# A change to a kernel

A Trainium2 kernel in Tile. Each change is traced through the code before it is run; then its result is given, and at the end why.

## The inputs

From the reference program:

~~~python
D_MODEL = 1024
BATCH = 1
SEQ = 1024
DEPTH = 2
DEC_BATCH = 8
DEC_SEQ = 4
PAST_LEN = 8192
PAGE_SIZE = 128
N_EVEN = (DEPTH + 1) // 2
N_ODD = DEPTH // 2
A_WIDTH = D_MODEL // 2
A_GROUP = 16
A_GROUPS = A_WIDTH // A_GROUP
A_STATE = 64
S5_MIN_STEP = 1e-3
S5_MAX_STEP = 1e-1
B_WIDTH = D_MODEL // 2
B_EXPAND = 128
B_HEADS = B_WIDTH // B_EXPAND
B_KDIM = B_EXPAND
B_VDIM = B_WIDTH // B_HEADS
B_CHUNK = 16
EVEN_SPLITS = tuple(int(s) for s in np.cumsum([A_WIDTH, A_WIDTH, B_WIDTH, B_WIDTH, B_WIDTH]))
EVEN_IN = 2 * A_WIDTH + 4 * B_WIDTH
C_HEAD = 64
C_HEADS = D_MODEL // C_HEAD
C_DECAY_LORA = max(32, int(round(1.8 * D_MODEL ** 0.5 / 32)) * 32)
C_AAA_LORA = max(32, int(round(1.8 * D_MODEL ** 0.5 / 32)) * 32)
C_MV_LORA = max(32, int(round(1.3 * D_MODEL ** 0.5 / 32)) * 32)
C_GATE_LORA = max(32, int(round(0.6 * D_MODEL ** 0.8 / 32)) * 32)
C_VRES_LAYERS = max(N_ODD - 1, 0)
DECAY_SCALE = math.exp(-0.5)
RMS_EPS = 1e-6
GN_EPS = 64e-5
~~~

The reference program's inputs, by name, type and shape:

~~~text
x_prompt: float32 [1, 1024, 1024]
x_sample: float32 [8, 4, 1024]
state_ssm_re: float32 [1, 8, 32, 64]
state_ssm_im: float32 [1, 8, 32, 64]
state_hgrn: float32 [1, 8, 4, 128, 128]
state_wkv: float32 [1, 8, 16, 64, 64]
state_shift: float32 [1, 8, 1024]
norm_w: float32 [2, 1024]
final_norm_w: float32 [1024]
even_w_in: float32 [1, 1024, 3072]
even_w_out: float32 [1, 1024, 1024]
ssm_lambda_re: float32 [1, 32, 64]
ssm_lambda_im: float32 [1, 32, 64]
ssm_log_step: float32 [1, 32]
ssm_b_re: float32 [1, 32, 64, 16]
ssm_b_im: float32 [1, 32, 64, 16]
ssm_c_re: float32 [1, 32, 16, 64]
ssm_c_im: float32 [1, 32, 16, 64]
ssm_d: float32 [1, 32, 16]
ssm_glu_w: float32 [1, 512, 512]
ssm_glu_b: float32 [1, 512]
hgrn_lower_bounds: float32 [1, 512]
hgrn_norm_w: float32 [1, 128]
rw_mix: float32 [1, 6, 1024]
rw_w_rkvz: float32 [1, 4, 1024, 1024]
rw_w0: float32 [1, 1024]
rw_w1: float32 [1, 1024, 64]
rw_w2: float32 [1, 64, 1024]
rw_a0: float32 [1, 1024]
rw_a1: float32 [1, 1024, 64]
rw_a2: float32 [1, 64, 1024]
rw_v0: float32 [0, 1024]
rw_v1: float32 [0, 1024, 32]
rw_v2: float32 [0, 32, 1024]
rw_g1: float32 [1, 1024, 160]
rw_g2: float32 [1, 160, 1024]
rw_k_k: float32 [1, 1024]
rw_k_a: float32 [1, 1024]
rw_r_k: float32 [1, 16, 64]
rw_ln_w: float32 [1, 1024]
rw_ln_b: float32 [1, 1024]
rw_w_o: float32 [1, 1024, 1024]
~~~

## The kernel

This version passes the check below. Parts that the changes do not touch are left out, as marked.

~~~python
import math
from contextlib import ExitStack
from functools import partial
import concourse.bass as bass
import concourse.tile as tile
from concourse import mybir
from concourse.masks import make_identity
F32 = mybir.dt.float32
F32R = mybir.dt.float32r
U32 = mybir.dt.uint32
I32 = mybir.dt.int32
AF = mybir.ActivationFunctionType
ALU = mybir.AluOpType
PSUM = bass.MemoryType.PSUM
D = 1024
SEQ = 1024
NB, NS = 8, 4
NT = SEQ + NB * NS
KT = D // 128
CH = 352
NCH = 3
UN = 2
HALF = ((0, 512, ((0, 512),)), (512, 544, ((0, 272), (272, 272))))
# ... lines 24 to 28 left out
class Builder:
    def __init__(self, tc, I, O, dbg=None):
        self.tc, self.nc, self.I, self.O = tc, tc.nc, I, O
# ... lines 32 to 37 stand in the diff
        self.rate0 = (1.2, 1.2, 1.0)
        self.wcount, self.wpool = 0, 0
        self.nzr, self.nbk, self.nxh = 5, 4, 9
    def dump(self, name, src, idx=None):
        if name in self.dbg:
            dst = self.dbg[name]
            if idx is not None:
                dst = dst[idx]
            self.nc.sync.dma_start(dst, src)
    def dma(self, out, in_):
        self.nc.sync.dma_start(out, in_)
# ... lines 49 to 51 left out
    def evac(self, out, in_, cols, bias_to=None):
        ca, cd = 110 + 0.83 * cols, 80 + 1.04 * cols
        if bias_to == "act" or (bias_to is None and self.load["act"] + ca <= self.load["dve"] + cd):
            self.load["act"] += ca
            return self.nc.scalar.activation(out, in_, AF.Copy)
        self.load["dve"] += cd
        return self.nc.vector.tensor_copy(out, in_)
    def split(self, hi, lo, x, lo_pool=False):
        self.nc.scalar.activation(hi, x, AF.Copy)
        e = self.nc.gpsimd if lo_pool else self.nc.vector
        e.tensor_tensor(out=lo, in0=x, in1=hi.bitcast(F32), op=ALU.subtract)
    def constants(self):
# ... lines 64 to 66 left out
        self.ones = cp.tile([128, 128], F32, name="ones")
        nc.vector.memset(self.ones, 1.0)
        self.eps = cp.tile([128, 1], F32, name="eps")
# ... lines 70 to 77 left out
    def rstd_rows(self, ss, n):
        nc = self.nc
        nc.scalar.activation(ss, ss, AF.Sqrt, bias=self.eps[:n], scale=1.0 / D)
        nc.vector.reciprocal(out=ss, in_=ss)
# ... lines 82 to 85 left out
        ps = self.pq.tile([128, 128], F32, tag="xs", name="bc", bufs=3)
# ... lines 87 to 89 left out
        nc, I, V = self.nc, self.I, self.nc.vector
        c0, n, cuts = HALF[hf]
# ... lines 92 to 98 left out
            ss = xp.tile([128, 2], F32, tag="ss", name="ss", bufs=2)
# ... lines 100 to 108 left out
            ps = self.pq.tile([128, KT, 32], F32, tag="xs", name="tx", bufs=3)
# ... lines 110 to 113 left out
        xs = []
        for k in range(KT):
            x = self.xx.tile([128, 554], F32, tag="xn", name="x", bufs=8)
# ... lines 117 to 134 left out
        c0, n, cuts = HALF[hf]
        xs = []
        for k in range(KT):
            x = self.xx.tile([128, 554], F32, tag="xn", name="x", bufs=8)
# ... lines 139 to 141 left out
    def proj_in(self, hf, xs, order):
        nc = self.nc
        W = self.I["even_w_in"][0]
        c0, n, cuts = HALF[hf]
# ... lines 146 to 149 left out
            def out(ps, q0, q):
                if kind in (1, 2, 5):
                    self.load["act"] += 400
                    nc.scalar.activation(ev[:, q0:q0 + q], ps, AF.Silu)
                else:
                    self.evac(ev[:, q0:q0 + q], ps, q)
# ... lines 156 to 165 left out
        G = self.nc.gpsimd
# ... lines 167 to 177 left out
        nc, I = self.nc, self.I
        T = lambda name, *sh: sp.tile([128, *sh], F32, name=name)
# ... lines 180 to 188 left out
            ps = self.pq.tile([128, 32], F32, tag="xs", name="lps", bufs=3)
# ... lines 190 to 193 left out
        V, G = nc.vector, nc.gpsimd
        V.tensor_scalar(out=lr, in0=lr, scalar1=-1e-4, scalar2=None, op0=ALU.min)
        ls = T("ls", 32)
        self.dma(ls[:1], I["ssm_log_step"])
        ps = self.pq.tile([128, 32], F32, tag="xs", name="lps", bufs=3)
        nc.tensor.matmul(ps, self.ones[:1, :], ls[:1, :], start=True, stop=True)
        step, lrs, ang, rn, r = T("step", 32), T("lrs", 32), T("ang", 32), T("rn", 32), T("r", 32)
        en, er, ep, ek = T("en", 32), T("er", 32), T("ep", 32), sp.tile([128, 32], I32, name="ek")
# ... lines 202 to 222 left out
        V.tensor_tensor(out=lrs, in0=lr, in1=step, op=ALU.mult)
        V.tensor_tensor(out=ang, in0=li, in1=step, op=ALU.mult)
# ... lines 225 to 227 left out
        V.tensor_scalar(out=lrs, in0=lrs, scalar1=8.0, scalar2=None, op0=ALU.mult)
# ... lines 229 to 232 left out
        V.tensor_scalar(out=r, in0=r, scalar1=3.1415925, scalar2=-3.1415925, op0=ALU.min, op1=ALU.max)
        sn, hs, cs = T("sn", 32), T("hs", 32), T("cs", 32)
        nc.scalar.activation(sn, r, AF.Sin)
        nc.scalar.activation(hs, r, AF.Sin, scale=0.5)
        V.tensor_tensor(out=cs, in0=hs, in1=hs, op=ALU.mult)
        V.tensor_scalar(out=cs, in0=cs, scalar1=-2.0, scalar2=1.0, op0=ALU.mult, op1=ALU.add)
# ... lines 239 to 252 left out
        V.tensor_tensor(out=pr[:, :, 1], in0=mag, in1=cs, op=ALU.mult)
        V.tensor_tensor(out=pi[:, :, 1], in0=mag, in1=sn, op=ALU.mult)
# ... lines 255 to 261 left out
        V.tensor_tensor(out=den, in0=lr, in1=lr, op=ALU.mult)
        V.tensor_tensor(out=nr, in0=li, in1=li, op=ALU.mult)
        V.tensor_tensor(out=den, in0=den, in1=nr, op=ALU.add)
        V.reciprocal(out=den, in_=den)
        V.tensor_scalar(out=nr, in0=pr[:, :, 1], scalar1=1.0, scalar2=None, op0=ALU.subtract)
        nli = T("nli", 32)
        V.tensor_scalar(out=nli, in0=li, scalar1=-1.0, scalar2=None, op0=ALU.mult)
        cmul(V, cr, ci, (nr, pi[:, :, 1]), (lr, nli))
        V.tensor_tensor(out=cr, in0=cr, in1=den, op=ALU.mult)
        V.tensor_tensor(out=ci, in0=ci, in1=den, op=ALU.mult)
# ... lines 272 to 278 left out
        V.tensor_scalar(out=self.xi, in0=self.xi, scalar1=sgn, scalar2=-1.0, op0=ALU.mult, op1=ALU.mult)
        self.gr, self.gi = K("gr", 32, 9), K("gi", 32, 9)
        V.tensor_scalar(out=self.gr, in0=pr, scalar1=sgn, scalar2=None, op0=ALU.mult)
        V.tensor_scalar(out=self.gi, in0=pi, scalar1=-1.0, scalar2=None, op0=ALU.mult)
        self.a4r, self.a4i = K("a4r", 32), K("a4i", 32)
        V.tensor_copy(self.a4r, pr[:, :, 4])
        V.tensor_scalar(out=self.a4i, in0=pi[:, :, 4], scalar1=sgn, scalar2=-1.0, op0=ALU.mult, op1=ALU.mult)
        V.tensor_scalar(out=sn, in0=sn, scalar1=sgn, scalar2=None, op0=ALU.mult)
# ... lines 287 to 321 left out
                st = sp.tile([128, 128], F32, tag="st", name="st", bufs=2)
                for c, nm in ((0, x), (64, y)):
                    self.dma(st[:, c:c + 64], I[f"state_ssm_{nm}"][0, 4 * q:4 * q + 4].rearrange("b g p -> (b g) p"))
                ps = self.pq.tile([128, 128], F32, tag="xs", name="hps", bufs=3)
# ... lines 326 to 331 left out
        nc, I = self.nc, self.I
        V, G = nc.vector, nc.gpsimd
        g0 = 8 * m + 4 * e
        gs = slice(g0, g0 + 4)
        T = lambda name, *sh, bufs=1, dt=F32: sp.tile([128, *sh], dt, tag=name, name=name, bufs=bufs)
        PS = lambda *sh: self.pq.tile([128, *sh], F32, tag="xs", name="xs", bufs=3)
# ... lines 338 to 359 left out
        ps = PS(4, 128)
# ... lines 361 to 367 left out
        ps = PS(4, 128)
# ... lines 369 to 373 left out
        V.tensor_tensor(out=dd[:16], in0=self.ident[:16, :16].unsqueeze(1).broadcast_to([16, 4, 16]),
                        in1=self.dT[:16, gs].unsqueeze(2).broadcast_to([16, 4, 16]), op=ALU.mult)
        V.tensor_tensor(out=KK[:16, :, 0:16], in0=KK[:16, :, 0:16], in1=dd[:16], op=ALU.add)
# ... lines 377 to 405 left out
        G.tensor_tensor(out=r1, in0=r1, in1=r2, op=ALU.add)
        Ht = T("Ht", 4, 128)
        V.tensor_tensor_scan(out=f2(Ht), data0=f2(dec), data1=f2(r1), initial=0.0, op0=ALU.mult, op1=ALU.add)
        m1, m2, ms = T("r1", 4, 128), T("r2", 4, 128), T("tb", 4, 128)
        G.tensor_tensor(out=m2, in0=Ht, in1=sinn, op=ALU.mult)
        V.tensor_tensor(out=m1, in0=Ht, in1=cosn, op=ALU.mult)
# ... lines 412 to 416 left out
        V.tensor_tensor(out=HP[:, :, 1:128], in0=m1[:, :, 0:127], in1=ms[:, :, 0:127], op=ALU.add)
        V.tensor_tensor(out=self.fin[:, gs].unsqueeze(2), in0=m1[:, :, 127:128], in1=ms[:, :, 127:128], op=ALU.add)
        sf, sg = self.sfin[:, :, gs], T("sg", NB, 4)
        bc = lambda t: t[:, gs].unsqueeze(1).broadcast_to([128, NB, 4])
        V.tensor_tensor(out=sf, in0=self.h0[:, :, gs], in1=bc(self.a4r), op=ALU.mult)
        V.tensor_tensor(out=sg, in0=self.h0s[:, :, gs], in1=bc(self.a4i), op=ALU.mult)
        V.tensor_tensor(out=sf, in0=sf, in1=sg, op=ALU.add)
        V.tensor_tensor(out=sf, in0=sf, in1=sinc[:].rearrange("p g b -> p b g"), op=ALU.add)
# ... lines 425 to 438 left out
        ps = self.pq.tile([128, 128], F32, tag="xs", name="fps", bufs=3)
        nc.tensor.transpose(ps[:32], self.fin, self.ident)
        ft = sp.tile([128, 128], F32, tag="st", name="st", bufs=2)
# ... lines 442 to 445 left out
            ps = self.pq.tile([128, 128], F32, tag="xs", name="fps", bufs=3)
            nc.tensor.transpose(ps, self.sfin[:, 4 * q:4 * q + 4, :].rearrange("p b g -> p (b g)"), self.ident)
            ft = sp.tile([128, 128], F32, tag="st", name="st", bufs=2)
# ... lines 449 to 452 left out
        nc, G, V = self.nc, self.nc.gpsimd, self.nc.vector
        K = lambda name, *sh, dt=F32: kp.tile([128, *sh], dt, name=name)
        f = K("cauf", 128)
        G.affine_select(out=f, in_=self.ones, pattern=[[1, 128]], compare_op=ALU.is_ge, fill=0.0, base=0,
                        channel_multiplier=-1)
# ... lines 458 to 460 left out
        G.affine_select(out=self.bm[:32], in_=self.ones[:32, :NB], pattern=[[-NS, NB]], compare_op=ALU.is_ge, fill=0.0,
                        base=0, channel_multiplier=1)
# ... lines 463 to 481 left out
    def hgrn_head(self, sp, hf, h):
# ... lines 483 to 486 left out
        W = lambda name, bufs=1: T(name, 544, bufs=bufs)[:, :n]
# ... lines 488 to 652 left out
    def heads_out(self, hf, gp):
        c0, n, cuts = HALF[hf]
# ... lines 655 to 658 left out
    def proj_out(self, hf):
        nc, V = self.nc, self.nc.vector
        c0, n, cuts = HALF[hf]
        heads, glus = self.heads[hf], self.glus[hf]
        for m in range(KT):
# ... lines 664 to 671 left out
            parts = [([x[:, 4:8] for x in w], heads), ([x[:, 0:4] for x in w], glus)]
# ... lines 673 to 683 left out
    def PS(self, *sh, tag="t"):
        return self.pq.tile([128, *sh], F32, tag=tag, name=tag, bufs=self.banks[tag])
    def weights2(self, src, nk, m=128, name="w"):
        with self.tc.high_priority():
            wh = self.wp.tile([128, nk, m], F32R, tag="wh", name=f"{name}h", bufs=2)
            wl = self.wp.tile([128, nk, m], F32R, tag="wl", name=f"{name}l", bufs=2)
            for k in range(0, nk, 4):
                ws = self.wp.tile([128, 4, m], F32, tag="ws", name=f"{name}s", bufs=2)
                if isinstance(src, tuple):
                    for i, x in enumerate(src):
                        self.dma(ws[64 * i:64 * i + 64], x[:, 128 * k:128 * k + 512].rearrange("p (k m) -> p k m", m=m))
                else:
                    self.dma(ws, src.rearrange("(k p) m -> p k m", p=128)[:, k:k + 4])
                self.wcount += 1
                self.split(wh[:, k:k + 4], wl[:, k:k + 4], ws, lo_pool=self.wcount % 8 < self.wpool)
        return wh, wl
    def stage(self, tag, *sh, dt=F32):
# ... lines 701 to 714 stand in the diff
        T = lambda tag, *sh, bufs=1: self.ev.tile([128, *sh], F32, tag=tag, name=tag, bufs=bufs)
        acc, rs = temp(), temp()
        if hf:
            hs = T("mt", 288, bufs=2)[:, 0:256].rearrange("p (k t) -> p k t", t=32)
            self.xn = []
            for k in range(KT):
                self.dma(hs[:, k], self.h1_d[k][:, SEQ:NT])
                x = self.xx.tile([128, 554], F32, tag="xn", name="xn", bufs=8)
                self.dma(x[:, 1:513], self.h1_d[k][:, c0:c0 + 512])
                self.xn.append(x)
        for k, x in enumerate(self.xn):
            sq = temp()
            A.activation(sq[:, 0:512], x[:, 1:513], AF.Square)
            if hf:
                A.activation(sq[:, 512:544], hs[:, k], AF.Square)
# ... lines 730 to 784 left out
    def pair(self, n):
        return [self.xx.tile([128, 544], F32R, tag=t, name=t, bufs=self.nxh) for t in ("xh", "xl")]
    def cut(self, t, n, m=128):
        h, l = self.pair(n)
        self.split(h[:m, :n], l[:m, :n], t[:m, :n])
        return h, l
    def mixed(self, hf, m):
        V, A = self.nc.vector, self.nc.scalar
        c0, n, cuts = HALF[hf]
        xs = []
        with self.tc.high_priority():
            for k, x in enumerate(self.xn):
                j = m * KT + k
                c, o = self.mix[:, j:j + 1], self.omix[:, j:j + 1]
# ... lines 799 to 805 stand in the diff
                    if hf and p0:
                        smp = x[:, 513:553].rearrange("p (b t) -> p b t", t=NS + 1)
                        s3 = lambda t: t[:, 256:288].rearrange("p (b t) -> p b t", t=NS)
# ... lines 809 to 815 stand in the diff
        with self.tc.high_priority():
            T = lambda tag: self.wp.tile([128, KT, 128], F32R, tag=tag, name=tag, bufs=2)
            plain, scaled = (T("wh"), T("wl")), (T("wh"), T("wl"))
            for k in range(0, KT, 4):
                ws, wm = (self.wp.tile([128, 4, 128], F32, tag="ws", name="ws", bufs=2) for i in range(2))
                for i, (nm, m) in enumerate(names):
                    cs = slice(64 * i, 64 * i + 64)
                    self.dma(ws[:, :, cs], self.I[f"rw_{nm}1"][0].rearrange("(k p) m -> p k m", p=128)[:, k:k + 4])
                    j = m * KT + k
                    self.nc.gpsimd.tensor_tensor(out=wm[:, :, cs], in0=ws[:, :, cs], op=ALU.mult,
                                                 in1=self.mix[:, j:j + 4].unsqueeze(2).broadcast_to([128, 4, 64]))
                for (h, l), x in ((plain, ws), (scaled, wm)):
                    self.split(h[:, k:k + 4], l[:, k:k + 4], x)
        return plain, scaled
    def plain(self, hf):
        V, A, G = self.nc.vector, self.nc.scalar, self.nc.gpsimd
        c0, n, cuts = HALF[hf]
        xs = []
# ... lines 834 to 844 left out
    def difference(self, hf):
        V, A, G = self.nc.vector, self.nc.scalar, self.nc.gpsimd
        c0, n, cuts = HALF[hf]
        xs = []
# ... lines 849 to 863 left out
    def second(self, t):
        src = self.I["rw_g2"][0, :, 128 * t:128 * t + 128]
        T = lambda tag, dt: self.gp.tile([128, 2, 128], dt, tag=tag, name=tag, bufs=1 if dt == F32 else 2)
        with self.tc.high_priority():
            ws, wh, wl = T("w2s", F32), T("w2h", F32R), T("w2l", F32R)
# ... lines 869 to 875 left out
    def product(self, ps, w, x, c0, n, first, last):
        (wh, wl), (xh, xl) = w, x
        cs = slice(c0, c0 + n)
        self.nc.tensor.matmul(ps, wh, xh[:, cs], start=first, stop=False)
        self.nc.tensor.matmul(ps, wh, xl[:, cs], start=False, stop=False)
        self.nc.tensor.matmul(ps, wl, xh[:, cs], start=False, stop=last)
    def evt(self, name="ev"):
        return self.ev.tile([128, 544], F32, tag="ev", name=name, bufs=3)
    def l1_first(self, hf):
        nc, I, V, A = self.nc, self.I, self.nc.vector, self.nc.scalar
        c0, n, cuts = HALF[hf]
        cs = slice(c0, c0 + n)
        lo = self.evt("lora")
        parts = self.lora_weights((("w", 1), ("a", 4)))
        xs = self.plain(hf), self.difference(hf)
        def first(ps, q0, q):
            A.activation(lo[0:64, q0:q0 + q], ps[0:64], AF.Tanh)
            A.activation(lo[64:128, q0:q0 + q], ps[64:128], AF.Copy)
        self.dense2(list(zip(parts, xs)), cuts, first)
        yield
        wa = self.cut(lo, n)
        later = []
        for j, m, dst, name in ((0, 0, self.r_d, "r"), (1, 2, self.k_d, "k"), (2, 3, self.v_d, "v")):
            xs = self.mixed(hf, m)
# ... lines 900 to 906 stand in the diff
                if later:
                    later.pop(0)()
                if name == "k":
                    self.key_sums(hf, t, ev[:, :n])
# ... lines 911 to 913 left out
                if name == "v" and hf:
                    self.made["v"] += 1
                yield
# ... lines 917 to 928 stand in the diff
    def rwkv_ready(self, hf, b):
        got = []
        def step(p):
            if got:
                self.rwkv_mask(hf, *got.pop())
            if p < 4:
                got.append(self.rwkv_pre(hf, 4 * b + p))
            else:
                self.rwkv_inverse(hf, b)
                self.made["x"] += 1
        return [partial(step, p) for p in range(5)]
    def l1_gate(self, hf):
        nc, I, V, A = self.nc, self.I, self.nc.vector, self.nc.scalar
        c0, n, cuts = HALF[hf]
        xs = self.mixed(hf, 5)
        gs = []
# ... lines 945 to 959 left out
        for t in range(KT):
            ms = slice(128 * t, 128 * t + 128)
            w = self.weights2(I["rw_w_rkvz"][0, 3, :, ms], KT)
            ev = self.evt()
            self.dense2([(w, xs)], cuts, lambda ps, q0, q: A.activation(ev[:, q0:q0 + q], ps, AF.Silu))
            wh, wl = self.second(t)
# ... lines 966 to 1058 left out
    def rwkv_pre(self, hf, p):
# ... lines 1060 to 1063 left out
        W = self.rwv
# ... lines 1065 to 1119 left out
    def blocks(self, d, i, h):
        o = 64 * h + 32 * i
        return d[o:o + 32].rearrange("s p c t -> (p c) s t")
    def rwkv_inverse(self, hf, b):
        V, G, A = self.nc.vector, self.nc.gpsimd, self.nc.scalar
        T = lambda name, *sh: self.prep.tile([128, *sh], F32, tag=name, name=name, bufs=1)
        N, X, tm = T("sN", 32, 32), T("sX", 32, 32), T("sT", 272)
# ... lines 1127 to 1132 left out
        for j in range(31):
            n = 31 - j
            w = tm[:, 0:(j + 1) * n].rearrange("p (s t) -> p s t", t=n)
            E.tensor_tensor(out=w, in0=X[:, 0:j + 1, j:j + 1].broadcast_to([128, j + 1, n]),
                            in1=N[:, j, j + 1:32].unsqueeze(1).broadcast_to([128, j + 1, n]), op=ALU.mult)
            E.tensor_tensor(out=X[:, 0:j + 1, j + 1:32], in0=X[:, 0:j + 1, j + 1:32], in1=w, op=ALU.subtract)
        for i, h, q in quarters:
            self.dma(self.blocks(self.x_d[hf][b], i, h), X[q])
        Xn = T("sN", 32, 32)
        A.activation(Xn[:64], X[:64].rearrange("q s t -> q t s"), AF.Copy)
        for h in range(2):
            self.dma(self.xn_d[hf][b][:, h].rearrange("t p c s -> (p c) t s"), Xn[32 * h:32 * h + 32])
    def chains(self):
        so, lead = self.stagger, self.lead
        todo = [(hf, p) for hf in range(2) for p in range(KT)]
# ... lines 1148 to 1161 stand in the diff
            for i, (hf, p) in enumerate(todo):
                c = slot - so * i
                if 0 <= c + lead < 8 and (c + lead) % UN == 0:
                    self.rwkv_load(hf, p, (c + lead) // UN, st[i])
            for i in range(N):
                c = slot - so * i
                if 0 <= c < 8:
# ... lines 1169 to 1176 stand in the diff
                    advance(prep[i][(c + UN) // UN], 6 // UN, self.ahead[1])
            if slot > so * (KT - 1) + 8:
                self.half_done = True
            yield
        for g in tail:
            advance(g)
    def rwkv_load(self, hf, p, u, st):
        T = lambda name, *sh, bufs: self.ch.tile([128, *sh], F32, tag=name, name=name, bufs=bufs)
        c0, n, cuts = HALF[hf]
        cs = slice(8 * hf + UN * u, 8 * hf + UN * u + UN)
        ZB, DT = T("ZB", UN, 4, 64, bufs=self.nzr), T("DT", 2, UN, 32, bufs=self.nzr + 1)
        self.dma(ZB, self.zb_d[p][:, cs])
        if u == 0:
            if hf:
                self.dma(self.SM[p][:, 2], self.v_d[p][:, SEQ:NT])
            st["y"] = T("y", 544, bufs=3)
        v = T("v", 64 * UN, bufs=self.nbk)
        self.dma(v, self.v_d[p][:, c0 + 64 * UN * u:c0 + 64 * UN * u + 64 * UN])
        x, xn = self.x_d[hf][p // 4], self.xn_d[hf][p // 4]
        DA = T("DA", 2, UN, 32, bufs=self.nbk)
        cs = slice(UN * u, UN * u + UN)
# ... lines 1198 to 1248 left out
    def rwkv_chain(self, hf, p, st):
# ... lines 1250 to 1253 left out
        PC, y = self.PC[p], st["y"]
        S = self.SA[p] if hf else None
        hrs = [slice(64 * h, 64 * h + 64) for h in range(2)]
        mm = nc.tensor.matmul
        for u in range(8 // UN):
            ZR, BK, DT, DA, v, M, BT, L = st[u]
            Ss = []
            for c in range(UN):
# ... lines 1262 to 1281 left out
                if S is None:
                    V.tensor_scalar(out=Sn, in0=px[:, 2], scalar1=PC[:, cc:cc + 1], scalar2=None, op0=ALU.mult)
                else:
                    V.scalar_tensor_tensor(out=Sn, in0=px[:, 2], scalar=PC[:, cc:cc + 1], in1=SP, op0=ALU.mult, op1=ALU.add)
# ... lines 1286 to 1289 left out
            for c in range(UN):
                Sc = Ss[c]
                if Sc is not None:
                    for h in range(2):
                        mm(py[hrs[h], c], Sc[hrs[h]], ZR[hrs[h], c, 1], start=True, stop=False)
                for h in range(2):
                    mm(py[hrs[h], c], L[:, c, hrs[h]], M[:, c, h, 1], start=Sc is None, stop=True)
            self.evac(y[:, 64 * UN * u:64 * UN * u + 64 * UN], py[:].rearrange("p c t -> p (c t)"), 64 * UN)
# ... lines 1298 to 1308 stand in the diff
            nc.tensor.transpose(pt[:64], st["S"], self.ident)
            fs = self.ch.tile([128, 128], F32, tag="fs", name="fs", bufs=1)
# ... lines 1311 to 1342 stand in the diff
        V, G, A = nc.vector, nc.gpsimd, nc.scalar
        T = lambda name, *sh, bufs=1, dt=F32: self.ch.tile([128, *sh], dt, tag=name, name=name, bufs=bufs)
        PS = self.PS
        hrs = [slice(64 * h, 64 * h + 64) for h in range(2)]
        st = I["state_wkv"][0, :, 2 * p:2 * p + 2]
        SS = self.stage("ZB", 4, NB, 64)
        S0, Sk = SS[:, 0], self.prep.tile([128, NB, 128], F32, tag="sN", name="S0k", bufs=1)
        self.dma(S0, st.rearrange("b h v k -> (h v) b k"))
        for h in range(2):
            self.dma(Sk[:64, :, hrs[h]], st[:, h].rearrange("b v k -> v b k"))
        pt = PS(128)
        nc.tensor.transpose(pt[:NB], PC[:, 16:24], self.ident)
        pr = T("fs", 128)
        self.evac(pr[:NB], pt[:NB], 128)
        self.dma(self.pc_d[p].rearrange("h b k -> b h k"), pr[:NB].rearrange("p (h k) -> p h k", h=2))
        PX = self.prep.tile([128, 2, NB, 64], F32, tag="sX", name="PB", bufs=1)
# ... lines 1359 to 1400 left out
        for i in range(NS - 1):
# ... lines 1402 to 1406 left out
            V.tensor_tensor(out=u, in0=x, in1=ps, op=ALU.subtract)
# ... lines 1408 to 1413 left out
        V.tensor_tensor(out=y[:, 512:544], in0=ZS[:, 32:64], in1=ps, op=ALU.add)
        ps = PS(NB, 64)
        nc.tensor.matmul(ps, L, BKm, start=True, stop=True)
        V.tensor_tensor(out=S0, in0=S0, in1=ps, op=ALU.add)
        G.tensor_tensor(out=S0, in0=S0, in1=PB, op=ALU.mult)
        self.dma(O["s_wkv"][0, :, 2 * p:2 * p + 2].rearrange("b h v k -> (h v) b k"), S0)
        yield
    def l1_out(self, hf):
# ... lines 1422 to 1467 stand in the diff
            yield
    def build(self):
# ... lines 1470 to 1476 left out
        self.h1_d = [dt(f"h1{m}", [128, NT]) for m in range(KT)]
        self.o_d = [dt(f"o{m}", [128, NT]) for m in range(KT)]
# ... lines 1479 to 1486 left out
        with tc.tile_pool(name="cst", bufs=1) as self.cp:
# ... lines 1488 to 1490 left out
            self.w0, self.a0 = self.vec(I["rw_w0"][0], "w0"), self.vec(I["rw_a0"][0], "a0")
            self.fw = self.vec(I["final_norm_w"], "fw")
            self.glub = self.vec(I["ssm_glu_b"][0], "glub")
            self.l1_small()
            with ExitStack() as st:
                self.pools(st)
                with ExitStack() as aux:
                    first = self.layer0(aux)
                with tc.tile_pool(name="rwk", bufs=1) as rk, ExitStack() as aux:
                    self.l1_pools(aux)
                    self.rwkv_constants(rk)
# ... lines 1502 to 1513 stand in the diff
        tc = self.tc
        P = lambda name, st, **kw: st.enter_context(tc.tile_pool(name=name, bufs=1, **kw))
        self.pq = P("l0ps", st, space=PSUM)
        self.keep, hk, hp = P("l0k", st), P("hgk", st), P("hg", st)
        self.rbc = [self.keep.tile([128, 544], F32, name=f"rbc{i}") for i in range(2)]
        self.done, self.xn = set(), []
        order = [b + h for h in range(4) for b in (12, 8, 16, 20)] + list(range(4, 8))
        with ExitStack() as s5:
            kp = P("s5k", s5)
            with ExitStack() as t:
# ... lines 1524 to 1526 left out
                for _ in self.proj_in(1, x1, range(4)):
# ... lines 1528 to 1551 left out
        with ExitStack() as t:
            gp = P("glu", t)
            first = self.l1_first(0)
            self.heads, self.glus = ([], []), ([], [])
            def rest():
# ... lines 1557 to 1562 left out
                yield from glus[0]
                while not ready(1):
# ... lines 1565 to 1567 left out
                yield from self.proj_out(0)
                self.norm1(0, lambda: gp.tile([128, 544], F32, tag="n", name="n", bufs=3))
                yield from glus[1]
                yield from self.proj_out(1)
            self.run((rest(), 1), (hgrn, self.rate0[2]))
        return first
    def layer1(self, first):
        tc, nc = self.tc, self.nc
# ... lines 1576 to 1582 stand in the diff
        self.norm1(1, lambda: self.ch.tile([128, 544], F32, tag="y", name="temp", bufs=3))
        self.run((gate, 1))
# ... lines 1585 to 1596 stand in the diff
        "rw_w0", "rw_w1", "rw_w2", "rw_a0", "rw_a1", "rw_a2", "rw_g1", "rw_g2", "rw_k_k", "rw_k_a", "rw_r_k",
        "rw_ln_w", "rw_ln_b", "rw_w_o"]
_OUTS = {"y_prompt": (1, 1024, 1024), "y_sample": (8, 4, 1024), "p_re": (1, 1, 32, 64), "p_im": (1, 1, 32, 64),
         "p_hgrn": (1, 1, 4, 128, 128), "p_wkv": (1, 1, 16, 64, 64), "p_shift": (1, 1, 1024), "s_re": (1, 8, 32, 64),
         "s_im": (1, 8, 32, 64), "s_hgrn": (1, 8, 4, 128, 128), "s_wkv": (1, 8, 16, 64, 64), "s_shift": (1, 8, 1024)}
def kernel(**inputs):
    import numpy as np
    from concourse import bacc
    from concourse.bass_utils import run_bass_kernel_spmd
    nc = bacc.Bacc("TRN2", target_bir_lowering=False, num_devices=1)
    arrays, I, O = {}, {}, {}
    for name in _INS:
        a = np.ascontiguousarray(inputs[name])
        arrays[f"in_{name}"] = a
        I[name] = nc.dram_tensor(f"in_{name}", a.shape, mybir.dt.from_np(a.dtype), kind="ExternalInput").ap()
# ... lines 1612 to 1617 left out
~~~

## The check

Each version is built for the chip and then run in the instruction-level simulator with its race detector on. The run must end, and the outputs must be finite and agree with the reference within bounds. A version can fail by a data race, a semaphore race, a deadlock, NaN or inf, wrong values, a read of memory that it has not written, or a refusal by the build. The simulator fills memory that was never written with NaN and refuses most reads of bytes that still belong to an earlier tile. Tile gives a tile its slot at its first write; tiles of one tag take their slots in the order in which the code first writes them, while other ready work may be reordered; a deadlock over slots is found when the kernel is built.

## Change 1, to the kernel above

~~~diff
--- before.py
+++ after.py
@@ -32,6 +32,7 @@
         self.dbg = dbg or {}
         self.load = {"act": 0.0, "dve": 0.0}
         self.sub_dve = ((0, 0), (0, 1), (1, 0), (1, 1))
+        self.early, self.klast, self.bal, self.rate2 = 6, True, True, 1.0
         self.stagger, self.lead, self.rate = 4, 4, 1.2
         self.banks = {"d": 2, "m": 2, "t": 2}
         self.ahead = (0, 0, 0)
@@ -701,14 +702,24 @@
         return self.prep.tile([128, *sh], dt, tag=tag, name=tag, bufs=2 if tag in ("ek", "es", "ea", "er") else 1)
     def bank(self):
         return self.dp.tile([128, 512], F32, tag="d", name="dps", bufs=self.banks["d"])
-    def dense2(self, parts, cuts, out, m=128):
+    def dense2(self, parts, cuts, out, m=128, last=False):
         terms = [(u, k, v) for (wh, wl), xs in parts for k, (a, b) in enumerate(xs) for u, v in ((wh, a), (wh, b), (wl, a))]
+        ps = {}
+        mm = lambda c0, n, i, u, k, v: self.nc.tensor.matmul(ps[c0], u[:, k, :], v[:, c0:c0 + n], start=i == 0,
+                                                             stop=i == len(terms) - 1)
+        if last:
+            for c0, n in cuts:
+                ps[c0] = self.bank()[:m, :n]
+            for i, t in enumerate(terms):
+                for c0, n in cuts:
+                    mm(c0, n, i, *t)
         for c0, n in cuts:
-            p = self.bank()[:m, :n]
-            for i, (u, k, v) in enumerate(terms):
-                self.nc.tensor.matmul(p, u[:, k, :], v[:, c0:c0 + n], start=i == 0, stop=i == len(terms) - 1)
+            if not last:
+                ps[c0] = self.bank()[:m, :n]
+                for i, t in enumerate(terms):
+                    mm(c0, n, i, *t)
             with self.tc.high_priority():
-                out(p, c0, n)
+                out(ps[c0], c0, n)
     def norm1(self, hf, temp):
         nc, V, G, A = self.nc, self.nc.vector, self.nc.gpsimd, self.nc.scalar
         c0, n, cuts = HALF[hf]
@@ -799,7 +810,11 @@
                 xh, xl = self.pair(n)
                 for p0 in (0, 256):
                     t, y = (self.ev.tile([128, 288], F32, tag=g, name=g, bufs=2) for g in ("mt", "mx"))
-                    A.activation(t[:, 0:256], x[:, 1 + p0:257 + p0], AF.Copy, scale=o)
+                    if p0 and self.bal:
+                        self.nc.gpsimd.tensor_scalar(out=t[:, 0:256], in0=x[:, 1 + p0:257 + p0], scalar1=o, scalar2=None,
+                                                     op0=ALU.mult)
+                    else:
+                        A.activation(t[:, 0:256], x[:, 1 + p0:257 + p0], AF.Copy, scale=o)
                     V.scalar_tensor_tensor(out=y[:, 0:256], in0=x[:, p0:p0 + 256], scalar=c, in1=t[:, 0:256],
                                            op0=ALU.mult, op1=ALU.add)
                     q = 256
@@ -809,7 +824,7 @@
                         A.activation(s3(t), smp[:, :, 1:5], AF.Copy, scale=o)
                         V.scalar_tensor_tensor(out=s3(y), in0=smp[:, :, 0:4], scalar=c, in1=s3(t), op0=ALU.mult, op1=ALU.add)
                         q = 288
-                    self.split(xh[:, p0:p0 + q], xl[:, p0:p0 + q], y[:, :q], lo_pool=True)
+                    self.split(xh[:, p0:p0 + q], xl[:, p0:p0 + q], y[:, :q], lo_pool=not p0 or not self.bal)
                 xs.append((xh, xl))
         return xs
     def lora_weights(self, names):
@@ -900,7 +915,7 @@
             for t in range(KT):
                 w = self.weights2(I["rw_w_rkvz"][0, j, :, 128 * t:128 * t + 128], KT)
                 ev = self.evt()
-                self.dense2([(w, xs)], cuts, lambda ps, q0, q: self.evac(ev[:, q0:q0 + q], ps, q))
+                self.dense2([(w, xs)], cuts, lambda ps, q0, q: self.evac(ev[:, q0:q0 + q], ps, q), last=self.klast and t == KT - 1)
                 self.dma(dst[t][:, cs], ev[:, :n])
                 if name in self.dbg:
                     self.dma(self.dbg[name][t][:, cs], ev[:, :n])
@@ -917,12 +932,16 @@
             if name == "r":
                 wh, wl = self.weights2((I["rw_w2"][0], I["rw_a2"][0]), KT)
                 for m in range(KT):
-                    for r0, bias, dst, name in ((0, self.w0, self.sw_d, "sw"), (64, self.a0, self.a_d, "aa")):
-                        rs, ev = slice(r0, r0 + 64), self.evt()
-                        for q0, q in cuts:
-                            ps = self.bank()[:, :q]
-                            self.product(ps, (wh[rs, m], wl[rs, m]), (wa[0][rs], wa[1][rs]), q0, q, True, True)
+                    both = [(slice(r0, r0 + 64), bias, dst, name, self.evt()) for r0, bias, dst, name in
+                            ((0, self.w0, self.sw_d, "sw"), (64, self.a0, self.a_d, "aa"))]
+                    for q0, q in cuts:
+                        pss = [self.bank()[:, :q] for x in both]
+                        for i, (u, v) in enumerate(((wh, wa[0]), (wh, wa[1]), (wl, wa[0]))):
+                            for ps, (rs, *_) in zip(pss, both):
+                                nc.tensor.matmul(ps, u[rs, m], v[rs, q0:q0 + q], start=i == 0, stop=i == 2)
+                        for ps, (rs, bias, dst, name, ev) in zip(pss, both):
                             A.activation(ev[:, q0:q0 + q], ps, AF.Sigmoid, bias=bias[:, m:m + 1])
+                    for rs, bias, dst, name, ev in both:
                         self.dma(dst[m][:, cs], ev[:, :n])
                         self.dump(name, ev[:, :n], (m, slice(0, 128), cs))
                     yield
@@ -1148,14 +1167,15 @@
         st = [dict() for _ in todo]
         prep = [[self.rwkv_prep(hf, p, u, st[i]) for u in range(8 // UN)] for i, (hf, p) in enumerate(todo)]
         chain = [self.rwkv_chain(hf, p, st[i]) for i, (hf, p) in enumerate(todo)]
-        tail = [self.rwkv_tail(hf, p, st[i]) for i, (hf, p) in enumerate(todo)]
+        side = [self.rwkv_side(hf, p, st[i]) for i, (hf, p) in enumerate(todo)]
+        tail = [self.rwkv_tail(hf, p, st[i], side[i]) for i, (hf, p) in enumerate(todo)]
         def advance(g, n=1000, ahead=0):
             with self.tc.high_priority(offset=ahead):
                 for _ in range(n):
                     if next(g, self) is self:
                         return
         N = len(todo)
-        for slot in range(-lead, so * (N - 1) + 12):
+        for slot in range(-lead, so * (N - 1) + 10):
             while any(hf and (c == -lead and (self.made["v"] <= p or self.made["x"] < 3 + p // 4) or c == 8 and self.made["g"] <= p)
                       for (hf, p), c in ((x, slot - so * i) for i, x in enumerate(todo))):
                 yield
@@ -1169,8 +1189,11 @@
                     advance(prep[i][c // UN], ahead=self.ahead[1])
                     advance(chain[i], 1, self.ahead[0])
             for i in range(N):
-                if slot - so * i >= 8:
+                c = slot - so * i
+                if c >= 8:
                     advance(tail[i], 4, self.ahead[2])
+                elif c >= self.early:
+                    advance(side[i], 3)
             for i in range(N):
                 c = slot - so * i
                 if -UN <= c < 8 - UN:
@@ -1298,11 +1321,34 @@
             st["S"] = S
             st[u] = None
             yield
-    def rwkv_tail(self, hf, p, st):
+    def rwkv_side(self, hf, p, st):
+        c0, n, cuts = HALF[hf]
+        V = self.nc.vector
+        bon, v = (self.prep.tile([128, 544], F32, tag=x, name=x, bufs=2)[:, :n] for x in ("ek", "es"))
+        st["bon"] = bon, v
+        for t, d in ((bon, self.rk_d), (v, self.v_d)):
+            self.dma(t, d[p][:, c0:c0 + n])
+        self.within(n, cuts, bon, self.blkr, lambda cs, ps: V.tensor_tensor(out=v[:, cs], in0=v[:, cs], in1=ps, op=ALU.mult))
+        yield
+        if hf:
+            yield from self.rwkv_sample(p, self.SM[p], self.PC[p], st["y"])
+    def within(self, n, cuts, x, ones, each, lo_pool=True):
+        h, l = (self.prep.tile([128, 544], F32R, tag=t, name=t, bufs=1)[:, :n] for t in ("e2", "e1"))
+        self.split(h, l, x, lo_pool=lo_pool)
+        for q0, q in cuts:
+            cs = slice(q0, q0 + q)
+            ps = self.PS(q)
+            self.nc.tensor.matmul(ps, ones, h[:, cs], start=True, stop=False)
+            self.nc.tensor.matmul(ps, ones, l[:, cs], start=False, stop=True)
+            each(cs, ps)
+    def rwkv_tail(self, hf, p, st, side):
         nc, I, O = self.nc, self.I, self.O
         V, G, A = nc.vector, nc.gpsimd, nc.scalar
         c0, n, cuts = HALF[hf]
         c1 = lambda t: t[:, p:p + 1]
+        g = self.prep.tile([128, 544], F32, tag="ea", name="ea", bufs=2)[:, :n]
+        self.dma(g, self.g_d[p][:, c0:c0 + n])
+        yield from side
         W, y = self.rwv, st["y"][:, :n]
         if hf:
             pt = self.PS(128)
@@ -1311,32 +1357,25 @@
             self.evac(fs[:64], pt[:64], 128)
             self.dma(O["p_wkv"][0, 0, 2 * p:2 * p + 2].rearrange("h v k -> v h k"), fs[:64].rearrange("p (h k) -> p h k", h=2))
             yield
-            yield from self.rwkv_sample(p, self.SM[p], self.PC[p], y)
         if "y_rw" in self.dbg:
             self.dma(self.dbg["y_rw"][p][:, c0:c0 + n], y)
-        T = lambda name, dt=F32: self.prep.tile([128, 544], dt, tag=name, name=name, bufs=1 if name[1].isdigit() else 2)[:, :n]
-        bon, v, g = T("ek"), T("es"), T("ea")
-        for t, d in ((bon, self.rk_d), (v, self.v_d), (g, self.g_d)):
-            self.dma(t, d[p][:, c0:c0 + n])
-        def within(x, ones, each):
-            h, l = T("e2", F32R), T("e1", F32R)
-            self.split(h, l, x, lo_pool=True)
-            for q0, q in cuts:
-                cs = slice(q0, q0 + q)
-                ps = self.PS(q)
-                nc.tensor.matmul(ps, ones, h[:, cs], start=True, stop=False)
-                nc.tensor.matmul(ps, ones, l[:, cs], start=False, stop=True)
-                each(cs, ps)
-        within(bon, self.blkr, lambda cs, ps: V.tensor_tensor(out=v[:, cs], in0=v[:, cs], in1=ps, op=ALU.mult))
-        within(y, self.blkmr, lambda cs, ps: V.tensor_tensor(out=y[:, cs], in0=y[:, cs], in1=ps, op=ALU.subtract))
+        bon, v = st["bon"]
+        last = hf and p == KT - 1
+        self.within(n, cuts, y, self.blkmr, lambda cs, ps: V.tensor_tensor(out=y[:, cs], in0=y[:, cs], in1=ps, op=ALU.subtract),
+                    not last)
         rst = bon
         self.lnexp(A.activation(rst, y, AF.Square))
-        within(rst, self.blkmr, lambda cs, ps: A.activation(rst[:, cs], ps, AF.Ln, bias=self.gneps))
+        self.within(n, cuts, rst, self.blkmr, lambda cs, ps: A.activation(rst[:, cs], ps, AF.Ln, bias=self.gneps), not last)
         A.activation(rst, rst, AF.Exp, scale=-0.5)
         V.scalar_tensor_tensor(out=y, in0=y, scalar=c1(W["ln_w"]), in1=rst, op0=ALU.mult, op1=ALU.mult)
         V.scalar_tensor_tensor(out=y, in0=y, scalar=c1(W["ln_b"]), in1=v, op0=ALU.add, op1=ALU.add)
-        G.tensor_tensor(out=y, in0=y, in1=g, op=ALU.mult)
-        self.dma(self.o_d[p][:, c0:c0 + n], y)
+        (V if last else G).tensor_tensor(out=y, in0=y, in1=g, op=ALU.mult)
+        if hf and p >= 4 and self.direct:
+            self.made["cut"].append(self.cut(y, n))
+        else:
+            self.dma(self.o_d[p][:, c0:c0 + n], y)
+        if hf:
+            self.made["o"] += 1
         yield
     def rwkv_sample(self, p, SM, PC, y):
         nc, I, O, pp = self.nc, self.I, self.O, self.pq
@@ -1422,46 +1461,58 @@
         nc, V, G, A = self.nc, self.nc.vector, self.nc.gpsimd, self.nc.scalar
         c0, n, cuts = HALF[hf]
         T = lambda tag, *sh, bufs=1: self.ev.tile([128, *sh], F32, tag=tag, name=tag, bufs=bufs)
-        xs = []
-        for k in range(KT):
-            t = self.evt("o")
-            self.dma(t[:, :n], self.o_d[k][:, c0:c0 + n])
-            xs.append(self.cut(t, n))
-        yield
         acc = self.stage("er", 544)
         hs = []
-        for m in range(KT):
-            w = self.weights2(self.I["rw_w_o"][0, :, 128 * m:128 * m + 128], KT)
-            h = self.xx.tile([128, 554], F32, tag="xn", name="h2", bufs=8)
-            self.dma(h[:, :n], self.h1_d[m][:, c0:c0 + n])
-            self.dense2([(w, xs)], cuts, lambda ps, q0, q: V.tensor_tensor(
-                out=h[:, q0:q0 + q], in0=h[:, q0:q0 + q], in1=ps, op=ALU.add))
-            sq = self.evt("sq")
-            A.activation(sq[:, :n], h[:, :n], AF.Square)
-            if m == 0:
-                V.tensor_copy(acc[:, :n], sq[:, :n])
-            else:
-                V.tensor_tensor(out=acc[:, :n], in0=acc[:, :n], in1=sq[:, :n], op=ALU.add)
-            V.tensor_scalar(out=h[:, :n], in0=h[:, :n], scalar1=self.fw[:, m:m + 1], scalar2=None, op0=ALU.mult)
-            hs.append(h)
+        groups = ((0, 4), (4, 8)) if hf else ((0, 8),)
+        for k0, k1 in groups:
+            while hf and self.made["o"] < k1:
+                yield
+            cut = self.made["cut"] if k0 else []
+            xs = []
+            for k in range(k0, k1 - len(cut)):
+                t = self.evt("o")
+                self.dma(t[:, :n], self.o_d[k][:, c0:c0 + n])
+                xs.append(self.cut(t, n))
+            xs += cut
             yield
-        for i in range(5 if hf else 4):
-            q = 128 if i < 4 else 32
-            p0 = 128 * i
-            ss = self.ev.tile([128, 1], F32, tag="ss", name="ss", bufs=2)
-            ps = self.PS(1)
-            nc.tensor.matmul(ps[:q], acc[:, p0:p0 + q], self.ones[:, 0:1], start=True, stop=True)
-            V.tensor_copy(ss[:q], ps[:q])
-            self.rstd_rows(ss[:q], q)
+            for m in range(KT):
+                w = self.weights2(self.I["rw_w_o"][0, 128 * k0:128 * k1, 128 * m:128 * m + 128], k1 - k0)
+                if k0 == 0:
+                    h = self.xx.tile([128, 554], F32, tag="xn", name="h2", bufs=8)
+                    self.dma(h[:, :n], self.h1_d[m][:, c0:c0 + n])
+                    hs.append(h)
+                h = hs[m]
+                self.dense2([(w, xs)], cuts, lambda ps, q0, q: V.tensor_tensor(
+                    out=h[:, q0:q0 + q], in0=h[:, q0:q0 + q], in1=ps, op=ALU.add))
+                if k1 == KT:
+                    sq = self.evt("sq")
+                    A.activation(sq[:, :n], h[:, :n], AF.Square)
+                    if m == 0:
+                        V.tensor_copy(acc[:, :n], sq[:, :n])
+                    else:
+                        V.tensor_tensor(out=acc[:, :n], in0=acc[:, :n], in1=sq[:, :n], op=ALU.add)
+                    V.tensor_scalar(out=h[:, :n], in0=h[:, :n], scalar1=self.fw[:, m:m + 1], scalar2=None, op0=ALU.mult)
+                if hf == 0 and m == KT - 1:
+                    self.direct = True
+                yield
+        ss = self.ev.tile([128, 8], F32, tag="ss", name="ss", bufs=2)
+        ps = self.PS(8)
+        blocks = [(i, 128 * i, 128 if i < 4 else 32) for i in range(5 if hf else 4)]
+        for i, p0, q in blocks:
+            nc.tensor.matmul(ps[:q, i:i + 1], acc[:, p0:p0 + q], self.ones[:, 0:1], start=True, stop=True)
+        for q, i in ((128, slice(0, 4)), (32, slice(4, 5)))[:1 + hf]:
+            A.activation(ss[:q, i], ps[:q, i], AF.Sqrt, bias=self.eps[:q], scale=1.0 / D)
+            V.reciprocal(out=ss[:q, i], in_=ss[:q, i])
+        for i, p0, q in blocks:
             for f in range(2):
                 o = T("ev", 544, bufs=3)[:, 0:512]
                 ps = self.bank()
                 for j in range(4):
                     nc.tensor.transpose(ps[:q, 128 * j:128 * j + 128], hs[4 * f + j][:, p0:p0 + q], self.ident)
                 if f:
-                    A.activation(o[:q], ps[:q], AF.Copy, scale=ss[:q])
+                    A.activation(o[:q], ps[:q], AF.Copy, scale=ss[:q, i:i + 1])
                 else:
-                    V.tensor_scalar(out=o[:q], in0=ps[:q], scalar1=ss[:q], scalar2=None, op0=ALU.mult)
+                    V.tensor_scalar(out=o[:q], in0=ps[:q], scalar1=ss[:q, i:i + 1], scalar2=None, op0=ALU.mult)
                 dst = (self.O["y_prompt"][0, c0 + p0:c0 + p0 + 128] if i < 4 else
                        self.O["y_sample"].rearrange("b t d -> (b t) d"))
                 self.dma(dst[:, 512 * f:512 * f + 512], o[:q])
@@ -1502,12 +1553,12 @@
                     self.l1_constants(rk)
                     self.layer1(first)
     def run(self, *gs, back=None):
-        left = [[0.0, 1.0 / r, g] for g, r in gs]
+        left = [[0.0, r if callable(r) else lambda r=r: r, g] for g, r in gs]
         if back:
-            left.append([0.0, 1.0 / back[1], back[0]])
+            left.append([0.0, lambda: back[1], back[0]])
         while any(not back or x[2] is not back[0] for x in left):
             x = min(left, key=lambda x: x[0])
-            x[0] += x[1]
+            x[0] += 1.0 / x[1]()
             if next(x[2], self) is self:
                 left.remove(x)
     def layer0(self, st):
@@ -1576,7 +1627,8 @@
         self.blkr, self.blkmr = (self.ch.tile([128, 128], F32R, name=x) for x in ("blkr", "blkmr"))
         nc.vector.tensor_copy(self.blkr, self.blk)
         nc.vector.tensor_copy(self.blkmr, self.blkm)
-        self.made = {"v": 0, "g": 0, "x": 0}
+        self.made = {"v": 0, "g": 0, "x": 0, "o": 0, "cut": [], "first": False}
+        self.direct = False
         self.run((first, 1))
         gate = self.l1_gate(0)
         next(gate)
@@ -1585,12 +1637,13 @@
         self.half_done = False
         def second_half():
             yield from self.l1_first(1)
+            self.made["first"] = True
             yield from self.l1_gate(1)
             while not self.half_done:
                 yield
             yield from self.l1_out(0)
-        self.run((second_half(), 1), (self.chains(), self.rate))
-        self.run((self.l1_out(1), 1))
+            yield from self.l1_out(1)
+        self.run((second_half(), 1), (self.chains(), lambda: self.rate2 if self.made["first"] else self.rate))
 _INS = ["x_prompt", "x_sample", "state_ssm_re", "state_ssm_im", "state_hgrn", "state_wkv", "state_shift", "norm_w",
         "final_norm_w", "even_w_in", "even_w_out", "ssm_lambda_re", "ssm_lambda_im", "ssm_log_step", "ssm_b_re",
         "ssm_b_im", "ssm_c_re", "ssm_c_im", "ssm_d", "ssm_glu_w", "ssm_glu_b", "hgrn_norm_w", "rw_mix", "rw_w_rkvz",
~~~

### Trace

1. The hunks, in order.
 - `__init__`: `early` 6, `klast`, `bal`, `rate2`.
 - `dense2`: with `last=True`, all cuts take a bank (tag "d", two slots) and the terms go outermost.
 - `mixed`: for p0 = 256 the scaled copy moves to GpSimd and the `lo` subtraction to VectorE.
 - `l1_first`: `last` for t = 7; the two LoRA products interleave over two banks and two "ev" tiles.
 - `chains`: new `side` generators, range end +12 becomes +10, side advanced at c = 6 and 7.
 - `rwkv_side`, `within`, `rwkv_tail`: "ek"/"es" are taken early, "ea" at tail start, the sample runs before the `st["S"]` transpose, and `cut` may replace the store to `o_d`.
 - `l1_out`: two K groups for hf = 1, yields per m, one `ss` [128, 8] and one PS(8).
 - `run`, `layer1`: callable rates, `l1_out(1)` inside `second_half`, new keys in `made`.

2. `dense2`. hf = 0 has one cut, so one bank. hf = 1 has (0, 272) and (272, 272), so two banks, and "d" has 2. Do two open groups erase each other's bits? By the Trainium skill's PSUM page, a `first_mm` clears only its own 2 KiB bank, and a [128, 512] F32 tile fills a bank exactly. Each group has start at i = 0 and stop at the last term. `out(ps[c0], c0, n)` reads after all terms of that bank. Closed.

3. `mixed`. `gpsimd.tensor_scalar` reads `x` (SBUF), scalar `o` [128, 1] F32, and writes `t` in SBUF; no PSUM operand. Result x·o, as the Copy with scale gave. For hf = 1, columns 256:288 of `t` still come from ScalarE, and `split` on q = 288 reads `y[:, :288]`, all written. Closed.

4. LoRA products. `pss` takes two banks, and `both` takes two of three "ev" slots; `lo` was last read by `self.cut(lo, n)`, already emitted. Terms (wh, wa[0]), (wh, wa[1]), (wl, wa[0]) match `product`. Rows 0:64 and 64:128 are different row tiles: do they write one bank together? The skill's PSUM page makes that a collision. Here each row tile owns its bank, and a bank's next user follows the Sigmoid that reads it. For the second cut of hf = 1, both banks are reused only after those reads. Comprehension variables do not leak, and `name` ending as "aa" matters to nothing printed after it. Closed.

5. Chain counts. N = 16, so = 4; slots run -4 to 69. For i = 15, c = slot - 60 reaches 9, so all eight chain slots occur. Unfinished tails end in `for g in tail: advance(g)`. For i = 7, c = 8 at slot 36; the hf = 0 tail reaches its final yield in one advance (an exhausted `side` makes `yield from side` return at once). `half_done` is set at slot 37, so `o_d[7]` is emitted before `l1_out(0)` loads it.

6. Early reads of `side`. At c = 6 `v_d[p]` is guarded by `self.made["v"] <= p` at c = -4. `rk_d[p]` is written in left-out code; for hf = 0 `first` has run to its end, and for hf = 1 the c = -4 wait on `made["x"]` stands ahead of it. `g_d` is still read from c = 8, behind the `made["g"]` wait. `st["y"]` is set by `rwkv_load` at c = -4. The sample writes `y[:, 512:544]` and the chain evacuations write 0:512: disjoint, and both precede the tail's read of all 544.

7. Do "ek" and "es" held from c = 6 to the tail close a slot cycle? Before slot 28, chains may stop for `made["x"] < 3` with i = 5 at c = 7 done: its `bon` and `v` hold one slot of two while `rwkv_pre(1, 0..3)` is emitted. One slot each remains. A cycle needs `rwkv_pre` or `rwkv_mask` to hold two "ek" or two "es" tiles at once, since the tail that frees `bon` comes later and wants "e1"/"e2". `rwkv_pre` and `rwkv_mask` are left out; no printed line takes two. It remains a residual risk, not a finding.

8. Neighbouring sides in hf = 1. Before side i+1 starts, when i is at c = 10, i has had 3 + 3 + 4 + 4 = 14 steps. Side and tail print one yield for the bonus, one after `p_wkv` and one final, plus the sample's. The sample's count is partly left out, but even two sides alive fit two slots. `rwkv_side`'s `within` is emitted without a yield, so the single "e1"/"e2" tiles do not span generators.

9. Does sample p = 0, with single slots "sN" and "sX", meet `rwkv_inverse(1, 1)`? Its first step is at slot 38. Slot 28 needs v ≥ 1; at 1.2 slots per yield, v = 8 comes 7 yields later, about slot 36. The sample therefore tends to follow the v loop. The old start was slot 40, so the margin shrank by two slots. The part up to `PX` prints no yield, so both tags are taken together. Closed as far as printed.

10. `st["S"]` is now transposed after the sample instead of before it, so the last S tile may live a little longer. Its tag and bufs are left out. Side gets six steps by c = 7, which may finish the sample already. Residual risk only.

11. "xh"/"xl", nine slots. `direct` turns true after m = 7 of `l1_out(0)`, when all readers of its eight pairs have been emitted. Afterwards group 0 takes 4 pairs and the chain cuts up to 4: 8 ≤ 9. If p = 4 and 5 were stored before `direct`, `cut` has 2 entries and range(4, 6) loads exactly k = 4, 5; `xs += cut` then gives 6, 7 in order. `while hf and self.made["o"] < k1` ensures every store or cut is emitted first. When all 8 are direct-eligible, range(4, 4) is empty. Closed.

12. `l1_out` data. hf = 1: group 0 uses rows 0:512 of `rw_w_o`, `weights2` with nk = 4; `h` = `h1` + half; group 1 adds the rest, then Square, `acc`, scale by `fw`. For hf = 0, k1 = 8 does all in one pass. "xn" holds eight `h`; the next eight wait on transposes already emitted. `acc` is first written at m = 0 of the last group; "er" has 2 slots.

13. Norm columns. Five start=True matmuls go to columns 0..4 of one bank. Does a later start lose earlier columns? The skill's PSUM page says only bits are cleared, not data, and none of these accumulates further. Reads are `ps[:128, 0:4]` and, for hf = 1, `ps[:32, 4:5]`: exactly what was written; hf = 0 takes only the first. Closed.

14. `run`: `r if callable(r) else lambda r=r: r` yields a callable for each entry. Spinning on `made["o"]` ends because chains need only v, x and g, all raised before `l1_out`. `made["first"]` and `self.direct` exist before use.

15. Space: the data of `ss` grows from 4 to 32 bytes per partition, in two slots; the tags keep their sizes.

16. Weighing. No printed line gives a fault. The riskiest new access is the direct `cut` from the chain into the "xh"/"xl" slots, closed by `if hf == 0 and m == KT - 1: self.direct = True`. The remaining doubt is a slot deadlock over "ek"/"es" or the S tile, which would need left-out lines. The forecast is that the version passes.

Verdict before the run: it passes the check (chance of passing: 75 in 100).

### Result

The version passed the check.

## Why change 1 passed

A near version produced NaN or inf:

~~~text
NonfiniteError: o7_112 has 69632 nan elements, 100%
~~~

From that version to this one (the hunks that bear on the fault; 10 others are left out):

~~~diff
--- before.py
+++ after.py
@@ -1450,9 +1468,11 @@
             while hf and self.made["o"] < k1:
                 yield
-            xs = self.made["cut"] if k0 else []
-            for k in range(k0 + len(xs), k1):
+            cut = self.made["cut"] if k0 else []
+            xs = []
+            for k in range(k0, k1 - len(cut)):
                 t = self.evt("o")
                 self.dma(t[:, :n], self.o_d[k][:, c0:c0 + n])
                 xs.append(self.cut(t, n))
+            xs += cut
             yield
             for m in range(KT):
~~~

The easiest break is `l1_out(1)`, group 1. The chains put the last `o` tiles of hf = 1 straight into `made["cut"]` once `self.direct` is true, and such a tile is never stored to `o_d`. Since p rises, the cut entries are the highest p, so the loads must cover the lowest k. `for k in range(k0, k1 - len(cut))` followed by `xs += cut` does that: with one entry it loads 4, 5, 6 and appends 7.

The near version had `xs = self.made["cut"] if k0 else []` and `for k in range(k0 + len(xs), k1)`. With one to three entries this skips the low tiles and always loads k = 7, whose columns 512:1056 were never written. The message fits: `o7`, 69632 = 128 × 544 elements, 100% NaN, exactly the slice `c0:c0 + n` for hf = 1. Its list order would also have paired products with the wrong weight rows. The message does not give the length. One entry or three would make `o7` the first unwritten slice loaded, while two would load `o6` first, so one or three is likely. With zero or four entries the old range would be right.

The deciding rule is from the code (what is stored and what is loaded), with the checker's NaN fill exposing it.

The trace in hindsight. The forecast was right. Step 11 decided it: "range(4, 6) loads exactly k = 4, 5" and "`xs += cut` then gives 6, 7 in order" is the protection the near version lacked.

Two details are false. Step 11 says "When all 8 are direct-eligible", but `p >= 4` allows only 4. Step 8 says i "has had 3 + 3 + 4 + 4 = 14 steps" before side i+1 starts; the loop over i is ascending, so i is also allowed its 4 at c = 10 first, making up to 18.

Steps 7, 8, 9 and 10 rested partly on left-out lines, and step 9's "about slot 36" is an estimate. The pass settles the slot-deadlock doubts of steps 7 and 10 for this build.

To carry over. When a producer may keep its last tiles on chip instead of storing them, check for partial counts that the consumer loads exactly the stored indices and joins both sets in weight order.
